# A change to a kernel

A Trainium2 kernel in raw Bass. Each change is traced through the code before it is run; then its result is given, and at the end why.

## The inputs

From the reference program:

~~~python
D_MODEL = 2048
BATCH = 1
SEQ = 1024
DEPTH = 1
DEC_BATCH = 8
DEC_SEQ = 16
PAST_LEN = 512
CHUNK = 64
QBLOCK = 128
D_ATTN = D_MODEL // 2
D_CONV = D_MODEL - D_ATTN
N_HEADS = 8
HEAD_DIM = D_ATTN // N_HEADS
N_KV_HEADS = 2
KV_GROUP = N_HEADS // N_KV_HEADS
KV_DIM = N_KV_HEADS * HEAD_DIM
N_IDX_HEADS = 16
IDX_DIM = 64
TOPK_MAX = 256
CONV_WIDTH = 3
RMS_EPS = 1e-6
SPLIT_SIZES = (D_ATTN, KV_DIM, KV_DIM, D_ATTN, N_IDX_HEADS * IDX_DIM, IDX_DIM, N_IDX_HEADS,
               D_CONV, D_CONV, D_CONV, D_CONV)
D_PROJ = 3 * D_ATTN + 2 * KV_DIM + N_IDX_HEADS * IDX_DIM + IDX_DIM + N_IDX_HEADS + D_CONV * 3
kernel_name = "hybrid_dsa_shortconv_stream_step"
_drawn_inputs = setup_inputs
def setup_inputs(seed: int = 0) -> dict:
    key = jax.random.key(seed)
    ks = jax.random.split(key, 12)
    f32 = jnp.float32
    return {
        "x_prompt": jax.random.normal(ks[0], (BATCH, SEQ, D_MODEL), f32),
        "x_sample": jax.random.normal(ks[1], (DEC_BATCH, DEC_SEQ, D_MODEL), f32),
        "cache_k": jax.random.normal(ks[2], (DEPTH, DEC_BATCH, PAST_LEN, N_KV_HEADS, HEAD_DIM), f32),
        "cache_v": jax.random.normal(ks[3], (DEPTH, DEC_BATCH, PAST_LEN, N_KV_HEADS, HEAD_DIM), f32),
        "cache_idx_k": jax.random.normal(ks[4], (DEPTH, DEC_BATCH, PAST_LEN, IDX_DIM), f32),
        "state_conv": jax.random.normal(ks[5], (DEPTH, DEC_BATCH, CONV_WIDTH - 1, D_CONV), f32),
        "g_pre": 1.0 + 0.05 * jax.random.normal(ks[6], (DEPTH, D_MODEL), f32),
        "w_in": jax.random.normal(ks[7], (DEPTH, D_MODEL, D_PROJ), f32) * D_MODEL ** -0.5,
        "w_conv": jax.random.normal(ks[8], (DEPTH, CONV_WIDTH, D_CONV), f32) * CONV_WIDTH ** -0.5,
        "w_out": jax.random.normal(ks[9], (DEPTH, D_MODEL, D_MODEL), f32) * D_MODEL ** -0.5,
        "g_post": 1.0 + 0.05 * jax.random.normal(ks[10], (DEPTH, D_MODEL), f32),
    }
def setup_inputs(seed=0):
    import zlib
    import numpy as np
    out = dict(_drawn_inputs(seed))
    spreads = {}
    factors = {}
    for name, (base, spread) in spreads.items():
        noise = np.random.default_rng([zlib.crc32(name.encode()), seed]).standard_normal(out[name].shape)
        drawn = base * np.exp(spread * noise) if base else spread * noise
        out[name] = __import__('jax').numpy.asarray(drawn.astype(out[name].dtype))
    for name, factor in factors.items():
        out[name] = (out[name] * factor).astype(out[name].dtype)
    return out
~~~

## The kernel

This version passes the check below. Parts that the changes do not touch are left out, as marked.

~~~python
from contextlib import ExitStack
import concourse.bass as bass
from concourse import mybir
F32 = mybir.dt.float32
F32R = mybir.dt.float32r
BF16 = mybir.dt.bfloat16
ALU = mybir.AluOpType
ACT = mybir.ActivationFunctionType
AX_X = mybir.AxisListType.X
P = 128
D = 2048
KT = D // P
SEQ, NB, NS = 1024, 8, 16
PAST = 512
T_A, T_B = 512 + NB * NS, 512
# ... lines 16 to 18 left out
TT = {"A": T_A // P, "B": T_B // P}
HD, IH, ID = 128, 16, 64
TOPK = 256
KEYS_S = PAST + NS
HALF_S = KEYS_S // 2
TOPK_S = min(TOPK, KEYS_S // 4)
PAD_S = -TOPK_S % 8
ROUNDS, ROUNDS_S = TOPK // 8, (TOPK_S + PAD_S) // 8
# ... lines 27 to 34 left out
_FIRST = ([("kiwi", 0, KI0)] + [("k", i, K0 + P * i) for i in range(2)] + [("v", i, V0 + P * i) for i in range(2)]
          + [("qi", i, QI0 + P * i) for i in range(8)] + [("q", i, Q0 + P * i) for i in range(8)])
_CONV = [t for c in range(8) for t in (("cg", c, CG0 + P * c), ("hc", c, HC0 + P * c),
# ... lines 38 to 44 stand in the diff
NT = len(TILES)
OUT_A, OUT_B = 2 * NP, 2 * NP + NO
PHASE_START = (0, NP, OUT_A, OUT_B)
PHASE_LAST = (NP - 1, OUT_A - 1, OUT_B - 1, NT - 1)
# ... lines 49 to 57 stand in the diff
EV_SPILLS = {}
TURN = {}
_c = [0, 0]
for _i, _t in enumerate(TILES):
    if _t[1] in BUFFERED:
        EV[_i] = len(EV)
        _c[EV[_i] % 2] += _t[1] in SPILLED
        EV_SPILLS[_i] = tuple(_c)
    if _t[1] in TURNED:
        TURN[_i] = len(TURN)
EV_TILE = {v: k for k, v in EV.items()}
def turned_before(n, group=None, kinds=TURNED):
# ... lines 70 to 75 stand in the diff
    return "A" if b < 4 else "B"
def pieces(b):
    n = P * (b + 1)
# ... lines 79 to 97 stand in the diff
    blocks = range(4) if group == "A" else range(4, 8)
    units = [(b, kv) for kv in range(2) for b in blocks]
    for i, (b, kv) in enumerate(units):
        if i == 0:
            out += [(("KK", group, 0), 2), (("QQ", *units[0]), 2)]
# ... lines 103 to 131 stand in the diff
    place([(("CHUNKS", 0), 1), (("CHUNKS", 1), 1), (("IK", "A"), 2)]
          + index_steps(2, US_A) + index_steps(3, US_A) + stream_index_steps(), 22, NP - 7)
    place([(("NX", i), 8) for i in range(5, 9)], NP - 6, NP - 1)
    softmax_b = softmax_steps("B", US_A)
    first = softmax_b[:3]
# ... lines 137 to 146 stand in the diff
TAIL = SLOTS * NT
SIDE = timetable()
ORDER = [s for slot in sorted(SIDE) for s in SIDE[slot]]
# ... lines 150 to 159 left out
    kind, n = step[0], NTH[step]
    same = [s for s in ORDER if s[0] == kind]
    before_it = ORDER[:POSITION[step]]
    if kind in ("KS", "QI") and n > 0:
# ... lines 164 to 173 left out
    if kind in ("IKS", "FIN") and n > 1:
# ... lines 175 to 183 left out
    kind = step[0]
# ... lines 185 to 188 left out
    group = step[1] if kind in ("IK", "KK", "VV") else group_of(step[1]) if kind in ("QI", "QQ") else "A"
# ... lines 190 to 201 left out
UNITS = sum(1 for s in ORDER if s[0] == "ZZ")
# ... lines 203 to 209 left out
def build(nc, x_prompt, x_sample, cache_k, cache_v, cache_idx_k, state_conv, g_pre, w_in, w_conv, w_out, g_post,
# ... lines 211 to 216 left out
    z_og = scratch("z_og", T_A, D)
    spill_to = {"q": z_q, "k": z_k, "kiwi": z_kiwi, "qi": z_qi, "ga": z_ga, "gb": z_mix[1024:D]}
    w_in_v = w_in[0].rearrange("(k p) e -> p k e", p=P)
    w_out_v = w_out[0].rearrange("(k p) e -> p k e", p=P)
# ... lines 221 to 227 left out
    with ExitStack() as ctx:
        def semaphores(names):
# ... lines 230 to 246 stand in the diff
            "z_dve")
        (sem_z_out, sem_qqs_ld, sem_ks_tr, sem_ks_cp, sem_ss_pe, sem_ss_max, sem_ss_nb, sem_ss_exp, sem_ss_norm,
         sem_ps_tr, sem_ps_cp, sem_pvs_pe, sem_vs_dve, sem_zs_out) = semaphores(
            "z_out qqs_ld ks_tr ks_cp ss_pe ss_max ss_nb ss_exp ss_norm ps_tr ps_cp pvs_pe vs_dve zs_out")
        (sem_o_ms, sem_o_rt, sem_o_rs, sem_fin, sem_fin_out, sem_dve_chain, sem_pool_chain) = semaphores(
            "o_ms o_rt o_rs fin fin_out dve_chain pool_chain")
        sem_w_ld = semaphore_ring("w_ld", RING)
        sem_evac = semaphore_ring("evac", 2)
        sem_ev_rdy = semaphore_ring("ev_rdy", 2)
        sem_ev_out = semaphore_ring("ev_out", 2)
        sem_nat_out = semaphore_ring("nat_out", 2)
# ... lines 258 to 265 left out
        def sb(name, shape, dt=F32, stack=ctx):
            return stack.enter_context(nc.sbuf_tensor(name, shape, dt))
        act_hi = sb("act_hi", [P, KT, T_A], F32R)
        act_lo = sb("act_lo", [P, KT, T_A], F32R)
        w_raw = sb("w_raw", [P, RING, KT // 2, P])
# ... lines 271 to 276 stand in the diff
        c_us = conv[:, 2440:2440 + NB * 18].rearrange("p (b t) -> p b t", b=NB)
        def z_place(g, k):
            ring, t = (4, 5)[g], (T_A, T_B)[g]
# ... lines 280 to 287 stand in the diff
        ident = sb("ident", [P, P])
        sel = sb("sel", [P, 112 + P])
        wcv = sb("wcv", [P, 3, 8])
        st = sb("st", [P, 8, 2 * NB])
# ... lines 292 to 298 stand in the diff
        x_stat = [[stat[:, 44 + 6 * u + i:45 + 6 * u + i] for i in range(4)] for u in range(2)]
        x_sums = [stat[:, 48 + 6 * u:50 + 6 * u] for u in range(2)]
        o_stat = [stat[:, 24 + 5 * i:29 + 5 * i] for i in range(4)]
        attention = ExitStack()
        F = sb("F", [P, 4096], F32, attention)
# ... lines 304 to 322 left out
        ikt, r_s = F[0:ID, 2560:2560 + KEYS_S], F[:, 3088:3088 + KEYS_S]
# ... lines 324 to 333 left out
        o_nat = sb("o_nat", [P, 4, D])
        fin_o = sb("fin_o", [P, 2, D])
# ... lines 336 to 341 stand in the diff
                return ps[:, a:a + 2, 0:T_A // 2], lambda t: t[:, 0:T_A].rearrange("p (a n) -> p a n", a=2)
            return ps[:, a, 0:T_B], lambda t: t[:, 0:T_B]
# ... lines 344 to 352 left out
        def _(sp):
            def spilled(group, kind, index):
                done = EV_SPILLS[tile_number(group, kind, index)]
                sp.wait_ge(sem_ev_out[0], 16 * done[0])
                sp.wait_ge(sem_ev_out[1], 16 * done[1])
            def load_weights(h):
# ... lines 359 to 373 stand in the diff
                    sp.wait_ge(sem_ik_lo, 1)
                    sp.wait_ge(sem_qi_lo, QI_A)
                rows = token_rows(x_prompt[0], xs, i)
                for c in range(2):
                    sp.dma_start(buf[c], rows[:, 1024 * c:1024 * (c + 1)]).then_inc(sem_x_ld[2 * slot + c], 16)
# ... lines 379 to 391 left out
            def spill(n):
                group, kind, index, _ = TILES[n]
                e, t, c = EV[n], TOKENS[group], COLUMN[group]
                sp.wait_ge(sem_ev_rdy[e % 2], e // 2 + 1)
                sp.dma_start(spill_to[kind][P * index:P * (index + 1), c:c + t], ev[:, e % 2, 0:t]
# ... lines 397 to 409 stand in the diff
                                   "v": (new_v_p[0, 0][:, index], new_v_s[0][:, :, index], P)}[kind]
                sp.dma_start(dst_p[rows].rearrange("(i p) d -> p i d", p=P), nat[:, 0:4, 0:w]
# ... lines 412 to 417 stand in the diff
                kind, n = step[0], NTH[step]
                if kind == "IK":
# ... lines 420 to 469 left out
                    sp.wait_ge(sem_ik_lo, 1 if group == "A" else 2)
# ... lines 471 to 531 left out
            def stores(step):
# ... lines 533 to 549 left out
                elif kind == "FIN":
                    i = step[1]
                    src = fin_o[:, i % 2] if i < 5 else o_nat[:, i - 5]
                    for c in range(2):
                        cut = slice(D // 2 * c, D // 2 * (c + 1))
                        sp.wait_ge(sem_fin, 2 * n + c + 1)
                        sp.dma_start(token_rows(y_prompt[0], ys, i)[:, cut], src[:, cut]).then_inc(sem_fin_out, 16)
            def load_final(i):
                sp.wait_ge(sem_z_out, 16 * UNITS)
                sp.wait_ge(sem_z_lo, 2 * KT)
# ... lines 560 to 566 stand in the diff
            sp.dma_start(gbc[:], g_pre[0:1, :].broadcast_to([P, D])).then_inc(sem_g_ld, 16)
# ... lines 568 to 580 left out
            for slot in range(TAIL + 1):
# ... lines 582 to 599 left out
                if n and s == 2 and TILES[n - 1][1] in SPILLED:
# ... lines 601 to 606 stand in the diff
                if slot == SLOTS * (OUT_A + 2):
                    sp.wait_ge(sem_hc_rdy, 16)
                    for c in range(8):
                        part = slice(P * c, P * c + P)
# ... lines 611 to 617 left out
            for step in SIDE[TAIL]:
# ... lines 619 to 624 stand in the diff
            sp.wait_ge(sem_z_out, 16 * UNITS)
            sp.wait_ge(sem_zs_out, 16)
            spilled("B", "ga", 7)
        @block.gpsimd
        def _(pool):
# ... lines 630 to 659 left out
        def _(pe):
# ... lines 661 to 680 left out
            def gemm(n, s):
                group = TILES[n][0]
                count = 2 if group == "A" else 1
                w = TOKENS[group] // count
                bank = 2 * (n % 2)
                if s == 0:
                    pe.wait_ge(sem_evac[n % 2], n // 2)
                steps, views = range(PER * s, PER * (s + 1)), range(count)
                if n == 0:
                    steps, views = range(2 * PER * (s % 4), 2 * PER * (s % 4 + 1)), (s // 4,)
                if s % 4 == 0 or n == 0:
                    pe.wait_ge(sem_w_lo, 2 * n + steps[0] // 8 + 1)
                if n == 0:
                    pe.wait_ge(sem_x_lo, 12 if s < 4 else NX_A)
# ... lines 695 to 702 stand in the diff
                            for x in views:
                                last = nc.tensor.matmul(ps[:, bank + x, 0:w], wt[:, r, k % 8], a[:, k, w * x:w * (x + 1)],
                                                        start=(k == 0 and wt is w_hi and a is act_hi),
# ... lines 706 to 713 stand in the diff
                for i in range(TT[TILES[n][0]]):
                    last = transpose(ps[:, a + i // 4, P * (i % 4):P * (i % 4) + P], ev[:, e % 2, P * i:P * i + P])
# ... lines 716 to 721 stand in the diff
                                                start=(i == 0), stop=(i == len(operands) - 1))
                return last
            def index_step(step):
                kind, n = step[0], NTH[step]
                if kind == "HEAD":
                    _, b, hp = step
                    pe.wait_ge(sem_ik_lo, NTH["IK", group_of(b)] + 1)
                    pe.wait_ge(sem_qi_lo, NTH["QI", b, hp // 4] + 1)
# ... lines 730 to 746 left out
                elif kind == "HS":
                    _, b, j = step
                    pe.wait_ge(sem_iks_cp, b + 1)
                    pe.wait_ge(sem_qs_ld, 16 * 25)
                    pe.wait_ge(sem_hs_r, n)
                    for x in range(2):
                        lhs = qs_v[:, b, 8 * j:8 * j + 8].rearrange("p h q -> p (h q)")
                        last = nc.tensor.matmul(ps[:, 4 + x, 0:HALF_S], lhs, ikt[:, HALF_S * x:HALF_S * (x + 1)],
# ... lines 755 to 765 stand in the diff
                for i, (lhs, rhs) in enumerate(((v_hi, pt_hi), (v_hi, pt_lo), (v_lo, pt_hi))):
                    last = nc.tensor.matmul(ps[:, 4, :], lhs[:, P * j:P * j + P], rhs[:, p % 2],
                                            start=(j == 0 and i == 0), stop=(j == count - 1 and i == 2))
                last.then_inc(sem_pv_pe, 1)
            def softmax_step(step):
# ... lines 771 to 775 left out
                    pe.wait_ge(sem_kk_lo, NTH["KK", group_of(b), kv] + 1)
                    pe.wait_ge(sem_s_max, max(n - 1, 0))
                    pe.wait_ge(sem_z_dve, u)
                    pe.wait_ge(sem_pt_lo, before(step, "PT"))
# ... lines 780 to 827 left out
                elif kind == "VS":
# ... lines 829 to 832 left out
                    for kv in range(2):
                        for t in range(5):
                            r = P if t < 4 else NS
                            v = (vs[:, t] if t < 4 else vs_new)[:, P * kv:P * kv + P]
                            last = nc.tensor.matmul(ps[:, 6, 64 * kv:64 * kv + 64], v,
                                                    pts[0:r, t, 64 * kv:64 * kv + 64], start=(t == 0), stop=(t == 4))
                    last.then_inc(sem_pvs_pe, 1)
            pe.wait_ge(sem_const, 1)
            for m in range(12):
# ... lines 842 to 848 stand in the diff
                if n and s == 1 and TILES[n - 1][1] in TURNED:
                    turn(n - 1)
                if n == NP - 1 and s % 2:
                    for i in range(4):
                        norm_unit(NX_A + 2 * (s - 1) + i)
# ... lines 854 to 860 stand in the diff
                return nc.scalar.activation(out, in_, ACT.Copy)
            def split_high(h):
                if h < 2 * NT:
                    act.wait_ge(sem_w_ld[h % RING], 16 * (h // RING + 1))
                    act.wait_ge(sem_gemm, max(h - RING + 1, 0))
                    copy(w_hi[:, h % RING], w_raw[:, h % RING]).then_inc(sem_w_hi, 1)
# ... lines 867 to 879 left out
            def unit_high(m):
# ... lines 881 to 883 left out
                if m >= NX_A:
                    passed(0, 4 * j + 3)
                copy(act_hi[:, 4 * j:4 * j + 4, t:t + P], ps[:, 4 + m % 4].rearrange("p (r t) -> p r t", r=4)
# ... lines 887 to 893 stand in the diff
                else:
                    act.wait_ge(sem_passed, 6 * phase + s + 1 - (s > 3))
            def z_high(g, k):
                m, t = k + KT * g, TOKENS["AB"[g]]
                passed(1 + g, k)
                place, loaded, count = z_place(g, k)
                act.wait_ge(loaded, count)
                copy(act_hi[:, k, 0:t], place).then_inc(sem_z_hi, 1)
            def evacuate(n):
# ... lines 903 to 906 left out
                if kind in BUFFERED and kind != "gb":
# ... lines 908 to 914 left out
                    if kind not in TURNED:
                        act.wait_ge(sem_ev_rdy[e % 2], e // 2 + 1)
                        act.sem_inc(sem_evac[n % 2], 1)
                elif kind == "cg":
                    act.wait_ge(sem_hc_rdy, c)
                    copy(like(c_cg), src).then_inc(sem_cg_rdy, 1)
                    act.wait_ge(sem_cg_rdy, c + 1)
                    act.sem_inc(sem_evac[n % 2], 1)
                elif kind == "gb":
                    act.wait_ge(sem_gb_used, c)
# ... lines 925 to 941 stand in the diff
                    w = 512 if step[1] == "A" else 1024
                    act.wait_ge(sem_ik_ld, 32 if step[1] == "A" else 96)
# ... lines 944 to 946 left out
                elif kind == "QI":
                    act.wait_ge(sem_qi_ld, 32 * (n + 1))
                    act.wait_ge(sem_head_pe, 2 * before(step, "HEAD"))
# ... lines 950 to 952 left out
                elif kind == "HEAD":
                    for odd in range(2):
                        act.wait_ge(sem_head_pe, 2 * n + 1 + odd)
                        v, _ = score_view(4 + 2 * odd, step[1])
                        nc.scalar.activation(v, v, ACT.Relu, scale=(ID * IH * 1.0) ** -0.5).then_inc(sem_relu, 1)
                elif kind == "IKS":
                    b = step[1]
                    act.wait_ge(sem_iks_tr, b + 1)
                    act.wait_ge(sem_hs_pe, 2 * b)
                    if b == 0:
# ... lines 963 to 968 stand in the diff
                    w = 512 if step[1] == "A" else 1024
# ... lines 970 to 976 left out
                    act.wait_ge(sem_pv_pe, before(step, "PT"))
# ... lines 978 to 1040 left out
            for slot in range(TAIL + SLOTS):
                n, s = divmod(slot, SLOTS)
                if n and s == 0:
# ... lines 1044 to 1051 stand in the diff
                if slot < TAIL:
                    for step in SIDE.get(slot, ()):
                        index_step(step)
                        softmax_step(step)
                        root_step(step)
# ... lines 1057 to 1066 stand in the diff
            chain = [0]
            def link(ins):
# ... lines 1069 to 1103 left out
            def z_low(g, k):
                m, t = k + KT * g, TOKENS["AB"[g]]
                dve.wait_ge(sem_z_hi, m + 1)
                low(act_lo[:, k, 0:t], z_place(g, k)[0], act_hi[:, k, 0:t]).then_inc(sem_z_lo, 1)
# ... lines 1108 to 1151 left out
            def conv_gate(n):
                group, _, c, _ = TILES[n]
                t, e = TOKENS[group], EV[n]
                dve.wait_ge(sem_gb_silu, c + 8 * (group == "B") + 1)
                out, turned = ev_free(e)
                dve.wait_ge(sem_ev_out[e % 2], out)
                dve.wait_ge(sem_nat_pe, turned)
# ... lines 1159 to 1161 left out
                dve.sem_inc(sem_gb_used, 1)
            def turned_out(n):
                group, kind, index, _ = TILES[n]
# ... lines 1165 to 1185 stand in the diff
                if kind == "kiwi":
                    w0 = 0 if group == "A" else 5
# ... lines 1188 to 1193 stand in the diff
                    w = 512 if step[1] == "A" else 1024
                    dve.wait_ge(sem_ik_hi, n + 1)
                    low(keys_lo[:, 0:w], raw[:, 0:w], keys_hi[:, 0:w]).then_inc(sem_ik_lo, 1)
                elif kind == "QI":
                    dve.wait_ge(sem_qi_hi, n + 1)
                    cut = (slice(64, 128), slice(1024 * step[2], 1024 * step[2] + 1024))
                    low(qv[cut], qraw[64:128, :], qv[cut]).then_inc(sem_qi_lo, 1)
# ... lines 1201 to 1216 left out
                elif kind == "TK":
# ... lines 1218 to 1222 left out
                        dve.wait_ge(sem_isum, 2 * before(step, "HEAD"))
# ... lines 1224 to 1227 left out
                    if last_rounds(step):
# ... lines 1229 to 1231 left out
                        dve.sem_inc(sem_mask, 1)
                elif kind == "CHUNKS":
                    w = P * (step[1] + 1)
                    dve.wait_ge(sem_mask_out, 16 * MASKS.index(step[1]))
                    link(nc.vector.memset(msk[:, 0, 0:w], 0.0))
                    link(nc.vector.memset(msk[0:64, 0, w - 64:w], NEG_MASK))
# ... lines 1238 to 1249 stand in the diff
            def divide(b, h, n):
                dve.wait_ge(sem_s_exp, n + 1)
                link(nc.vector.reciprocal(rs[:, h:h + 1], sm[:, h:h + 1]))
                p = p_all[:, h, 0:P * (b + 1)]
                nc.vector.tensor_scalar(p, p, rs[:, h:h + 1], None, ALU.mult).then_inc(sem_s_norm, 1)
# ... lines 1255 to 1272 left out
                        dve.wait_ge(sem_pt_pe, before(step, "PT"))
                        dve.wait_ge(sem_x_read, 9)
                        dve.wait_ge(sem_pvs_pe, before(step, "VS"))
                    v, like = score_view(4 + 2 * (h % 2), b)
                    nc.vector.tensor_tensor_reduce(out=like(p_all[:, h]), in0=v, in1=like(msk[:, NTH["QQ", b, kv] % 2]),
                                                   scale=1.0, scalar=-3.0e38, op0=ALU.add, op1=ALU.max,
                                                   accum_out=mx[:, h:h + 1]).then_inc(sem_s_max, 1)
# ... lines 1280 to 1291 left out
                    dve.wait_ge(sem_pv_pe, before(step, "PT"))
# ... lines 1293 to 1314 left out
                                            ).then_inc(sem_vs_dve, 1)
            def final_step(step):
# ... lines 1317 to 1323 stand in the diff
                    dve.wait_ge(sem_o_rt, n + 1)
                    link(inverse_root(o_stat))
# ... lines 1326 to 1345 left out
            for slot in range(TAIL + SLOTS):
# ... lines 1347 to 1351 left out
                if n and s == 1 and TILES[n - 1][1] == "gb":
# ... lines 1353 to 1358 stand in the diff
                if slot < TAIL:
                    for step in SIDE.get(slot, ()):
                        index_step(step)
                        softmax_step(step)
                        final_step(step)
# ... lines 1364 to 1373 stand in the diff
def final_slot(i):
# ... lines 1375 to 1394 left out
~~~

## The check

Each version is built for the chip and then run in the instruction-level simulator with its race detector on. The run must end, and the outputs must be finite and agree with the reference within bounds. A version can fail by a data race, a semaphore race, a deadlock, NaN or inf, wrong values, a read of memory that it has not written, or a refusal by the build. The simulator fills memory that was never written with NaN and refuses most reads of bytes that still belong to an earlier tile.

## Change 1, to the kernel above

~~~diff
--- before.py
+++ after.py
@@ -38,7 +38,8 @@
                                        ("bg", c, BG0 + P * c), ("gb", c, GB0 + P * c))]
 _GATE = [("ga", i, GA0 + P * i) for i in range(8)]
 PROJ = {"A": _FIRST + _CONV + _GATE, "B": _FIRST + _GATE[:6] + _CONV + _GATE[6:]}
-OUTP = [("o", i, P * i) for i in range(KT)]
+OUTP = [("o", i, 2 * P * (i // 2)) for i in range(KT)]
+OW, PAIRS = 2 * P, KT // 2
 NP, NO = len(PROJ["A"]), len(OUTP)
 TILES = ([("A", *t) for t in PROJ["A"]] + [("B", *t) for t in PROJ["B"]]
          + [("A", *t) for t in OUTP] + [("B", *t) for t in OUTP])
@@ -49,9 +50,9 @@
 SLOTS = 8
 PER = KT // SLOTS
 RING = 3
-TURNED = ("kiwi", "k", "v", "o")
+TURNED = ("kiwi", "k", "v")
 SPILLED = ("kiwi", "k", "qi", "q", "ga", "gb")
-BUFFERED = SPILLED + ("v", "o")
+BUFFERED = SPILLED + ("v",)
 def tile_number(group, kind, index):
     return next(n for n, t in enumerate(TILES) if t[:3] == (group, kind, index))
 EV = {}
@@ -70,6 +71,14 @@
     return sum(1 for x in TURN if x < n and TILES[x][1] in kinds and group in (None, TILES[x][0]))
 def block_column(b):
     return P * b + (P if b >= 4 else 0)
+def z_pieces(slot):
+    n, s = divmod(slot, SLOTS)
+    if n == PHASE_LAST[1]:
+        return [(0, 2 * s), (0, 2 * s + 1)]
+    late = [(1, k) for k in (0, 1, 2, 3, 4, 5, 6, 7)]
+    if n == PHASE_LAST[2]:
+        return late[2 * s:2 * s + 2] if s < 4 else [(1, 8 + s - 4)]
+    return [(1, 12 + s)] if n == PHASE_LAST[2] + 1 and s < 4 else []
 def mask_half(b):
     return int(b != "s" and b >= 4)
 def group_of(b):
@@ -79,19 +88,19 @@
     k = 1 if n <= 512 else 2
     return k, n // k
 US_A, US_B = 1.63, 1.30
-IKW, PAUSE = 3, 0
-TKF, FA, FB, FS = 1.1, 1.0, 1.2, 1.0
+W = dict(top=1.1, head=1.15, first=2, keys=3, s=0.6, norm=1, pt=1.4, zz=1.5, hs=2.5, iks=2, sa=1.0, sb=1.2, streams=1.0,
+         ks=2, ss=2, ps=1.5, start=1.5, at=0, nx=0)
 def index_steps(b, us):
     n = P * (b + 1)
     out = [(("QI", b, 0), 1)]
     for hp in range(IH // 2):
-        out += [(("HEAD", b, hp), (2 * (n + 60) / 960 * 1.15 + 0.3) / us)] + ([(("QI", b, 1), 0)] if hp == 2 else [])
-    out[-1] = (out[-1][0], out[-1][1] + 2 / us)
-    return out + [(("TK", b, r), TKF * 2 * 2 * (n + 190) / 960 / us) for r in range(0, ROUNDS, 2)]
+        out += [(("HEAD", b, hp), (2 * (n + 60) / 960 * W["head"] + 0.3) / us)] + ([(("QI", b, 1), 0)] if hp == 2 else [])
+    out[-1] = (out[-1][0], out[-1][1] + W["first"] / us)
+    return out + [(("TK", b, r), W["top"] * 2 * 2 * (n + 190) / 960 / us) for r in range(0, ROUNDS, 2)]
 def stream_index_steps():
     out = [(("QS",), 2)]
     for b in range(NB):
-        out += [(("IKS", b), 2), (("HS", b, 0), 2), (("SEL", b, 0), 0), (("HS", b, 1), 2), (("SEL", b, 1), 0)]
+        out += [(("IKS", b), W["iks"]), (("HS", b, 0), 1.5), (("HS", b, 1), W["hs"]), (("SEL", b), 0)]
     return out + [(("ISCS",), 1)] + [(("TK", "s", r), 2) for r in range(0, ROUNDS_S, 2)]
 def softmax_steps(group, us):
     out = []
@@ -103,29 +112,27 @@
         if b == blocks[0]:
             out += [(("VV", group, kv), 1)]
         n = P * (b + 1)
-        out += [(("S", b, kv, h), ((n + 60) / 960 + n / 1920 + 0.6) / us) for h in range(4)]
-        out += [(("NRM", b, kv), (1 + n / 1000) / us), (("PT", b, kv, 0), 1.4 / us)]
+        out += [(("S", b, kv, h), ((n + 60) / 960 + n / 1920 + W["s"]) / us) for h in range(4)]
+        out += [(("NRM", b, kv), (W["norm"] + n / 1000) / us), (("PT", b, kv, 0), W["pt"] / us)]
         if i + 1 < len(units):
             if b == blocks[-1]:
                 out += [(("KK", group, 1), 0)]
             out += [(("QQ", *units[i + 1]), 0)]
-        out += [(("PT", b, kv, j), 1.4 / us) for j in range(1, b + 1)]
-        out += [(("ZZ", b, kv), 1.5 / us)]
+        out += [(("PT", b, kv, j), W["pt"] / us) for j in range(1, b + 1)]
+        out += [(("ZZ", b, kv), W["zz"] / us)]
     return out
 def stream_softmax_steps():
     out = [(("QQS",), 1), (("KS", 0), 3)]
     for b in range(NB):
-        out += [(("SS", b), 2)] + ([(("KS", b + 1), 2)] if b + 1 < NB else []) + [(("PS", b), 1.5), (("VS", b), 1)]
+        out += [(("SS", b), W["ss"])] + ([(("KS", b + 1), W["ks"])] if b + 1 < NB else []) + [(("PS", b), W["ps"]), (("VS", b), 1)]
     return out + [(("ZS",), 1)]
 PLACED = [0]
 def timetable():
     side = {}
-    def place(steps, tile, end, pause=0):
+    def place(steps, tile, end):
         at = float(SLOTS * tile)
         at = max(at, float(PLACED[0]))
         for step, width in steps:
-            if SLOTS * pause <= at < SLOTS * (pause + 1):
-                at = SLOTS * (pause + 1)
             side.setdefault(min(int(at), SLOTS * end - 1), []).append(step)
             at += width
         PLACED[0] = at
@@ -137,10 +144,10 @@
     softmax_b = softmax_b[3:]
     cut = [s[0] for s in softmax_b].index(("ZZ", 7, 0)) + 1
     early = [s for s in softmax_b[:cut] if s[0] not in (("KK", "B", 1), ("QQ", 4, 1))]
-    place([(s, FA * w) for s, w in softmax_steps("A", US_B)] + [(s, FS * w) for s, w in stream_softmax_steps()], NP + 1.5, NP + 22)
-    place([(("IK", "B"), IKW)] + [s for b in range(4, 7) for s in index_steps(b, US_B)]
-          + index_steps(7, US_B)[:12] + [(s, 0) for s, _ in first] + index_steps(7, US_B)[12:] + [(s, w * FB) for s, w in early], NP + 17, 2 * NP + 3, PAUSE)
-    place([(("KK", "B", 1), 2), (("QQ", 4, 1), 2)] + [(s, w * FB) for s, w in softmax_b[cut:]], 2 * NP + 1.7, OUT_B - 1)
+    place([(s, W["sa"] * w) for s, w in softmax_steps("A", US_B)] + [(s, W["streams"] * w) for s, w in stream_softmax_steps()], NP + W["start"], NP + 22)
+    place([(("IK", "B"), W["keys"])] + [s for b in range(4, 7) for s in index_steps(b, US_B)]
+          + index_steps(7, US_B)[:12] + [(s, 0) for s, _ in first] + index_steps(7, US_B)[12:] + [(s, w * W["sb"]) for s, w in early], NP + 17, 2 * NP + 3)
+    place([(("KK", "B", 1), 2), (("QQ", 4, 1), 2)] + [(s, w * W["sb"]) for s, w in softmax_b[cut:]], 2 * NP + 1.7, OUT_B - 1)
     place([(("RMS", "A"), 3)] + [(("FIN", i), 16) for i in range(5)], OUT_B + 1, OUT_B + 14)
     side[TAIL] = [("RMS", "B")] + [("FIN", i) for i in range(5, 9)]
     return side
@@ -230,17 +237,17 @@
             return tuple(ctx.enter_context(nc.semaphore(name)) for name in names.split())
         def semaphore_ring(name, k):
             return [ctx.enter_context(nc.semaphore(f"{name}{i}")) for i in range(k)]
-        (sem_w_hi, sem_w_lo, sem_gemm, sem_passed, sem_nat_pe, sem_nat_cp, sem_nat_sq, sem_cg_rdy, sem_hc_rdy,
+        (sem_w_hi, sem_w_lo, sem_gemm, sem_passed, sem_nat_pe, sem_nat_cp, sem_nat_sq, sem_o_cp, sem_og_out, sem_cg_rdy, sem_hc_rdy,
          sem_gb_silu, sem_gb_used, sem_const, sem_wcv_ld, sem_st_ld, sem_g_ld) = semaphores(
-            "w_hi w_lo gemm passed nat_pe nat_cp nat_sq cg_rdy hc_rdy gb_silu gb_used const wcv_ld st_ld g_ld")
+            "w_hi w_lo gemm passed nat_pe nat_cp nat_sq o_cp og_out cg_rdy hc_rdy gb_silu gb_used const wcv_ld st_ld g_ld")
         (sem_x_ssq, sem_x_ms, sem_x_rt, sem_x_rs, sem_x_sc, sem_x_rdy, sem_x_half, sem_x_read, sem_x_tr, sem_x_hi, sem_x_lo, sem_cs_out, sem_z_hi,
          sem_z_lo) = semaphores(
             "x_ssq x_ms x_rt x_rs x_sc x_rdy x_half x_read x_tr x_hi x_lo cs_out z_hi z_lo")
         (sem_ik_ld, sem_ik_hi, sem_ik_lo, sem_qi_ld, sem_qi_hi, sem_qi_lo, sem_head_pe, sem_relu, sem_isum, sem_mask,
          sem_mask_out) = semaphores(
             "ik_ld ik_hi ik_lo qi_ld qi_hi qi_lo head_pe relu isum mask mask_out")
-        (sem_qs_ld, sem_iks_tr, sem_iks_cp, sem_hs_pe, sem_hs_r, sem_sel_pe, sem_iscs) = semaphores(
-            "qs_ld iks_tr iks_cp hs_pe hs_r sel_pe iscs")
+        (sem_qs_ld, sem_iks_tr, sem_iks_cp, sem_hs_pe, sem_hs_relu, sem_hs_r, sem_sel_pe, sem_iscs) = semaphores(
+            "qs_ld iks_tr iks_cp hs_pe hs_relu hs_r sel_pe iscs")
         (sem_kk_ld, sem_kk_hi, sem_kk_lo, sem_vv_ld, sem_vv_hi, sem_vv_lo, sem_qq_hi, sem_qq_lo, sem_s_pe, sem_s_max,
          sem_s_nb, sem_s_exp, sem_s_norm, sem_pt_pe, sem_pt_hi, sem_pt_lo, sem_pv_pe, sem_z_dve) = semaphores(
             "kk_ld kk_hi kk_lo vv_ld vv_hi vv_lo qq_hi qq_lo s_pe s_max s_nb s_exp s_norm pt_pe pt_hi pt_lo pv_pe "
@@ -271,6 +278,7 @@
         w_hi = sb("w_hi", [P, RING, KT // 2, P], F32R)
         w_lo = sb("w_lo", [P, RING, KT // 2, P], F32R)
         ev = sb("ev", [P, 2, T_A])
+        o_stage = ev[:].rearrange("p u t -> p (u t)").rearrange("p (i d) -> p i d", d=OW)
         conv = sb("conv", [P, 3072])
         c_cg, c_y, c_g = conv[:, 0:T_A], conv[:, T_A:2 * T_A], conv[:, 2 * T_A:3 * T_A]
         c_up = conv[:, 1920:1920 + 514]
@@ -280,8 +288,8 @@
             r = k % ring
             return conv[:, t * r:t * (r + 1)], sem_z_ld[r], 16 * (k // ring + 1 + (KT // 4 if g and r < 4 else 0))
         x_junk = [conv[:, 2048 + 512 * i:2560 + 512 * i].bitcast(BF16) for i in range(2)]
-        o_junk = [conv[:, 2592 + 64 * i:2656 + 64 * i].bitcast(BF16) for i in range(5)]
         nat = sb("nat", [P, 5, P])
+        o_junk = [nat[:, i].bitcast(BF16) for i in range(5)]
         gbc = sb("gbc", [P, D])
         wi_nat = sb("wi_nat", [P, 9, IH])
         wicol = sb("wicol", [P, 2, NB])
@@ -292,7 +300,7 @@
         cs = sb("cs", [P, 8, 2 + 2 * NB])
         u_prev = sb("u_prev", [P, 8, 2])
         top8 = sb("top8", [P, 8])
-        o_ssq = sb("o_ssq", [P, 5, KT])
+        o_ssq = sb("o_ssq", [P, 5, PAIRS])
         stat = sb("stat", [P, 64])
         mx, nb_, sm, rs = (stat[:, 4 * i:4 * i + 4] for i in range(4))
         mx_s, nb_s, sm_s, rs_s = (stat[:, 16 + i:17 + i] for i in range(4))
@@ -336,6 +344,12 @@
         fin_x = sb("fin_x", [P, 2, D])
         ps = ctx.enter_context(nc.psum_tensor("ps", [P, 8, 512], F32))
         block = ctx.enter_context(nc.Block())
+        def out_weights(w, h):
+            return w[:, h % RING].rearrange("p k e -> p (k e)").rearrange("p (k e) -> p k e", e=OW)
+        def bank_use(pair, i):
+            return (3 * pair if pair < PAIRS else 3 * PAIRS + 2 * (pair - PAIRS)) + i // 2
+        def out_place(pair, i):
+            return ps[:, bank_use(pair, i) % 4, OW * (i % 2):OW * (i % 2 + 1)]
         def tile_view(n):
             a = 2 * (n % 2)
             if TILES[n][0] == "A":
@@ -359,15 +373,18 @@
                 if h < 2 * NT:
                     sp.wait_ge(sem_w_lo, max(h - RING + 1, 0))
                     _, kind, _, col = TILES[h // 2]
-                    src = (w_out_v if kind == "o" else w_in_v)[:, KT // 2 * (h % 2):KT // 2 * (h % 2 + 1), col:col + P]
-                    sp.dma_start(w_raw[:, h % RING], src).then_inc(sem_w_ld[h % RING], 16)
+                    dst, src = w_raw[:, h % RING], w_in_v[:, KT // 2 * (h % 2):KT // 2 * (h % 2 + 1), col:col + P]
+                    if kind == "o":
+                        q = h % 4
+                        dst, src = out_weights(w_raw, h), w_out_v[:, KT // 4 * q:KT // 4 * (q + 1), col:col + OW]
+                    sp.dma_start(dst, src).then_inc(sem_w_ld[h % RING], 16)
             def load_x(i):
                 buf = xh[i % 5 % 4] if i < 5 else xh[i - 5]
                 slot = i % 5 % 4 if i < 5 else i - 5
                 if i == 4:
                     sp.wait_ge(sem_x_read, 1)
                 if i in (5, 6):
-                    sp.wait_ge(sem_sel_pe, 2 * NB)
+                    sp.wait_ge(sem_sel_pe, NB)
                 if i == 7:
                     sp.wait_ge(sem_gb_used, 8)
                 if i == 8:
@@ -397,13 +414,7 @@
                              ).then_inc(sem_ev_out[e % 2], 16)
             def store_turned(n):
                 group, kind, index, _ = TILES[n]
-                if kind == "o" and group == "B":
-                    return
                 sp.wait_ge(sem_nat_cp, TURN[n] + 1)
-                if kind == "o":
-                    sp.dma_start(z_og[:, P * index:P * (index + 1)].rearrange("(i p) d -> p i d", p=P), nat[:]
-                                 ).then_inc(sem_nat_out[0], 16)
-                    return
                 rows = slice(0, 512) if group == "A" else slice(512, 1024)
                 dst_p, dst_s, w = {"kiwi": (new_ik_p[0, 0], new_ik_s[0], ID),
                                    "k": (new_k_p[0, 0][:, index], new_k_s[0][:, :, index], P),
@@ -412,6 +423,10 @@
                              ).then_inc(sem_nat_out[0], 16)
                 if group == "A":
                     sp.dma_start(dst_s.rearrange("b t d -> (b t) d"), nat[:, 4, 0:w]).then_inc(sem_nat_out[1], 16)
+            def store_product(n):
+                c = TILES[n][3]
+                sp.wait_ge(sem_o_cp, bank_use(TILES[n][2] // 2, 4) + 1)
+                sp.dma_start(z_og[:, c:c + OW].rearrange("(i p) d -> p i d", p=P), o_stage).then_inc(sem_og_out, 16)
             def key_columns(z, group):
                 return [z[:, 0:512]] if group == "A" else [z[:, 0:512], z[:, T_A:T_A + 512]]
             def index_loads(step):
@@ -560,7 +575,7 @@
                 sp.wait_ge(sem_fin, 2 * min(max(i - 1, 0), 5))
                 sp.wait_ge(sem_fin_out, 32 * (max(i - 1, 0) if i < 5 else i - 3 if i > 6 else 0))
                 if i < 5:
-                    sp.wait_ge(sem_nat_out[0], 16 * turned_before(OUT_B))
+                    sp.wait_ge(sem_og_out, 16 * PAIRS)
                     sp.dma_start(fin_o[:, i % 2], z_og[P * i:P * (i + 1)]).then_inc(sem_fx_ld[final_slot(i)], 16)
                 sp.dma_start(residual(i), token_rows(x_prompt[0], xs, i)).then_inc(sem_fx_ld[final_slot(i)], 16)
             load_x(0)
@@ -601,6 +616,8 @@
                     spill(n - 1)
                 if n and s == 4 and TILES[n - 1][1] in TURNED:
                     store_turned(n - 1)
+                if OUT_A < n <= OUT_B and s == 2 and TILES[n - 1][2] % 2:
+                    store_product(n - 1)
                 if slot == SLOTS * NP + 16:
                     sp.wait_ge(sem_x_rdy, 9)
                     sp.dma_start(gbc[:], g_post[0:1, :].broadcast_to([P, D])).then_inc(sem_g_ld, 16)
@@ -619,6 +636,7 @@
                 stores(step)
             sp.wait_ge(sem_cs_out, 16 * 16)
             sp.wait_ge(sem_fin_out, 32 * 9)
+            sp.wait_ge(sem_og_out, 16 * PAIRS)
             sp.wait_ge(sem_nat_out[0], 16 * turned_before(OUT_B))
             sp.wait_ge(sem_nat_out[1], 16 * turned_before(NP))
             sp.wait_ge(sem_mask_out, 16 * len(MASKS))
@@ -695,8 +713,6 @@
                 for k in steps:
                     if n == NP and k % 4 == 0:
                         pe.wait_ge(sem_x_lo, NX_A + k + 4)
-                    if n in (OUT_A, OUT_B):
-                        pe.wait_ge(sem_z_lo, k + 1 + KT * (n == OUT_B))
                     r = (2 * n + k // 8) % RING
                     for wt, parts in ((w_hi, (act_hi, act_lo)), (w_lo, (act_hi,))):
                         for a in parts:
@@ -706,8 +722,31 @@
                                                         stop=(k == KT - 1 and wt is w_lo))
                 if s % 4 == 3 and n or n == 0 and s in (5, 7):
                     last.then_inc(sem_gemm, 1)
-                elif n in PHASE_LAST[:3]:
+                elif n in PHASE_LAST[:2]:
                     last.then_inc(sem_passed, 1)
+            def out_gemm(n, s):
+                group, _, index, _ = TILES[n]
+                tiles, pair = TT[group], index // 2 + PAIRS * (group == "B")
+                quarter, h = 2 * (index % 2) + s // 4, 2 * n + s // 4
+                if s % 4 == 0:
+                    pe.wait_ge(sem_w_lo, h + 1)
+                units = [(k, i) for j in range(0, tiles, 2) for k in range(4) for i in range(j, min(j + 2, tiles))]
+                for x, (k, i) in enumerate(units[tiles * (s % 4):tiles * (s % 4 + 1)]):
+                    kk = 4 * quarter + k
+                    use = bank_use(pair, i)
+                    if kk == 0 and i % 2 == 0:
+                        if use < 4:
+                            pe.wait_ge(sem_evac[use // 2], NP)
+                        pe.wait_ge(sem_nat_sq, max(use - 3, 0))
+                    if pair % PAIRS == 0 and i == 0:
+                        pe.wait_ge(sem_z_lo, kk + 1 + KT * (group == "B"))
+                    z = slice(P * i, P * (i + 1))
+                    opens, closes = i % 2 == 0, i % 2 == 1 or i == tiles - 1
+                    for part, (a, wt) in enumerate(((act_hi, w_hi), (act_lo, w_hi), (act_hi, w_lo))):
+                        last = nc.tensor.matmul(out_place(pair, i), a[:, kk, z], out_weights(wt, h)[:, k],
+                                                start=(kk == 0 and part == 0 and opens), stop=(kk == KT - 1 and part == 2 and closes))
+                if s % 4 == 3:
+                    last.then_inc(sem_gemm, 1)
             def turn(n):
                 e, a = EV[n], 2 * (n % 2)
                 pe.wait_ge(sem_ev_rdy[e % 2], e // 2 + 1)
@@ -716,6 +755,7 @@
                 last.then_inc(sem_nat_pe, 1)
             def score_product(b, bank, operands):
                 k, c = pieces(b)
+                c = max(c, 2 * P)
                 for x in range(k):
                     for i, (lhs, rhs) in enumerate(operands):
                         last = nc.tensor.matmul(ps[:, bank + x, 0:c], lhs, rhs[:, c * x:c * (x + 1)],
@@ -755,11 +795,11 @@
                                                 start=True, stop=True)
                     last.then_inc(sem_hs_pe, 1)
                 elif kind == "SEL":
-                    _, b, j = step
-                    pe.wait_ge(sem_hs_r, n + 1)
+                    b = step[1]
+                    pe.wait_ge(sem_hs_r, 2 * (b + 1))
                     for x in range(2):
                         last = nc.tensor.matmul(ps[:, 6 + x, 0:HALF_S], sel[:, 112 - NS * b:112 - NS * b + P],
-                                                r_s[:, HALF_S * x:HALF_S * (x + 1)], start=(n == 0), stop=(n == 2 * NB - 1))
+                                                r_s[:, HALF_S * x:HALF_S * (x + 1)], start=(b == 0), stop=(b == NB - 1))
                     last.then_inc(sem_sel_pe, 1)
             def value_product(p, j, count):
                 pe.wait_ge(sem_pt_lo, p + 1)
@@ -842,7 +882,10 @@
                 norm_unit(m)
             for slot in range(TAIL):
                 n, s = divmod(slot, SLOTS)
-                gemm(n, s)
+                if TILES[n][1] == "o":
+                    out_gemm(n, s)
+                else:
+                    gemm(n, s)
                 if slot < 4:
                     norm_unit(12 + 2 * s)
                     norm_unit(13 + 2 * s)
@@ -854,7 +897,6 @@
                 for step in SIDE.get(slot, ()):
                     index_step(step)
                     softmax_step(step)
-            turn(NT - 1)
         @block.scalar
         def _(act):
             def copy(out, in_):
@@ -887,7 +929,9 @@
                      ).then_inc(sem_x_hi, 1)
             def passed(phase, k):
                 s = k // PER
-                if s == SLOTS - 1:
+                if phase == 2:
+                    act.wait_ge(sem_gemm, 2 * PHASE_LAST[2] + max(k // 4 - 1, 0))
+                elif s == SLOTS - 1:
                     act.wait_ge(sem_gemm, 2 * PHASE_LAST[phase] + 2)
                 elif s == 3:
                     act.wait_ge(sem_gemm, 2 * PHASE_LAST[phase] + 1)
@@ -925,17 +969,21 @@
                     nc.scalar.activation(like(c_g), src, ACT.Silu).then_inc(sem_gb_silu, 1)
                     act.wait_ge(sem_gb_silu, c + 1)
                     act.sem_inc(sem_evac[n % 2], 1)
-            def turned_squares(n):
-                a = 2 * (n % 2)
-                act.wait_ge(sem_nat_cp, TURN[n] + 1)
-                if TILES[n][:3] == ("B", "o", 0):
+            def product_squares(n):
+                group, _, index, _ = TILES[n]
+                pair = index // 2 + PAIRS * (group == "B")
+                act.wait_ge(sem_nat_sq, bank_use(pair, 0))
+                if pair == 0:
+                    act.wait_ge(sem_nat_out[0], 16 * turned_before(NT))
+                    act.wait_ge(sem_nat_out[1], 16 * turned_before(NP))
+                if pair == PAIRS:
                     act.wait_ge(sem_o_ms, 1)
-                for i in range(TT[TILES[n][0]]):
-                    last = nc.scalar.activation(o_junk[i], ps[:, a + i // 4, P * (i % 4):P * (i % 4) + P], ACT.Square,
-                                                accum_out=o_ssq[:, i, TILES[n][2]:TILES[n][2] + 1])
-                last.then_inc(sem_nat_sq, 1)
-                act.wait_ge(sem_nat_sq, TURN[n] - TURN[OUT_A] + 1)
-                act.sem_inc(sem_evac[n % 2], 1)
+                for i in range(TT[group]):
+                    act.wait_ge(sem_o_cp, bank_use(pair, i) + 1)
+                    last = nc.scalar.activation(o_junk[i], out_place(pair, i), ACT.Square,
+                                                accum_out=o_ssq[:, i, index // 2:index // 2 + 1])
+                    if i % 2 or i == TT[group] - 1:
+                        last.then_inc(sem_nat_sq, 1)
             def index_step(step):
                 kind, n = step[0], NTH[step]
                 if kind == "IK":
@@ -963,6 +1011,9 @@
                         act.wait_ge(sem_qs_ld, 16 * 25)
                     copy(ikt[:, PAST:KEYS_S], ik_new[:, NS * b:NS * (b + 1)])
                     copy(ikt[:, 0:PAST], ps[0:ID, 4, :]).then_inc(sem_iks_cp, 1)
+                elif kind == "HS" and step[2] == 1:
+                    act.wait_ge(sem_hs_pe, n + 1)
+                    nc.scalar.activation(ps[:, 4:6, 0:HALF_S], ps[:, 4:6, 0:HALF_S], ACT.Relu).then_inc(sem_hs_relu, 1)
             def softmax_step(step):
                 kind, n = step[0], NTH[step]
                 if kind == "KK":
@@ -1044,8 +1095,8 @@
                     evacuate(n - 1)
                 if n < NT and s in (0, 4):
                     split_high(2 * n + s // 4 + RING - 1)
-                if n and s == 2 and TILES[n - 1][1] == "o":
-                    turned_squares(n - 1)
+                if n and s == 0 and TILES[n - 1][1] == "o" and TILES[n - 1][2] % 2:
+                    product_squares(n - 1)
                 if n == NP - 1 and s % 2:
                     for i in range(4):
                         unit_high(NX_A + 2 * (s - 1) + i)
@@ -1057,10 +1108,8 @@
                         if step[0] == "NX":
                             squares(step[1])
                             root(step[1])
-                for g in range(2):
-                    if n == PHASE_LAST[1 + g]:
-                        z_high(g, 2 * s)
-                        z_high(g, 2 * s + 1)
+                for g, k in z_pieces(slot):
+                    z_high(g, k)
             root_step(("RMS", "B"))
         @block.vector
         def _(dve):
@@ -1165,21 +1214,8 @@
                 m, a, k = TURN[n], 2 * (n % 2), TT[TILES[n][0]]
                 dve.wait_ge(sem_nat_pe, m + 1)
                 first = ps[:, a].rearrange("p (i d) -> p i d", i=4)
-                if (group, kind) != ("B", "o"):
-                    dve.wait_ge(sem_nat_out[0], 16 * m)
-                    dve.wait_ge(sem_nat_out[1], 16 * turned_before(n, "A", TURNED[:3]))
-                if kind == "o":
-                    if n == OUT_A:
-                        dve.wait_ge(sem_g_ld, 32)
-                    if n == OUT_B:
-                        dve.wait_ge(sem_z_out, 16 * UNITS)
-                    g = gbc[:, P * index:P * (index + 1)]
-                    if group == "A":
-                        nc.vector.tensor_tensor(nat[:, 4], ps[:, a + 1, 0:P], g, ALU.mult)
-                    out = nat[:, 0:4] if group == "A" else o_nat[:, :, P * index:P * (index + 1)]
-                    nc.vector.tensor_tensor(out, first, g.unsqueeze(1).broadcast_to([P, 4, P]), ALU.mult
-                                            ).then_inc(sem_nat_cp, 1)
-                    return
+                dve.wait_ge(sem_nat_out[0], 16 * m)
+                dve.wait_ge(sem_nat_out[1], 16 * turned_before(n, "A"))
                 if k == 5:
                     nc.vector.tensor_copy(nat[:, 4], ps[:, a + 1, 0:P])
                 link(nc.vector.tensor_copy(nat[:, 0:4], first))
@@ -1188,6 +1224,24 @@
                     link(nc.vector.tensor_copy(wi_nat[:, w0:w0 + k], nat[:, 0:k, ID:ID + IH]))
                 dve.sem_inc(sem_nat_cp, 1)
                 dve.sem_inc(sem_evac[n % 2], 1)
+            def product_out(n):
+                group, _, index, c = TILES[n]
+                pair = index // 2 + PAIRS * (group == "B")
+                dve.wait_ge(sem_gemm, 2 * n + 2)
+                if pair == 0:
+                    dve.wait_ge(sem_g_ld, 32)
+                    dve.wait_ge(sem_ev_out[0], 16 * EV_SPILLS[max(EV)][0])
+                    dve.wait_ge(sem_ev_out[1], 16 * EV_SPILLS[max(EV)][1])
+                    dve.wait_ge(sem_nat_pe, len(TURN))
+                if group == "A":
+                    dve.wait_ge(sem_og_out, 16 * pair)
+                if pair == PAIRS:
+                    dve.wait_ge(sem_z_out, 16 * UNITS)
+                for i in range(TT[group]):
+                    out = o_stage[:, i] if group == "A" else o_nat[:, i, c:c + OW]
+                    last = nc.vector.tensor_tensor(out, out_place(pair, i), gbc[:, c:c + OW], ALU.mult)
+                    if i % 2 or i == TT[group] - 1:
+                        last.then_inc(sem_o_cp, 1)
             def index_step(step):
                 kind, n = step[0], NTH[step]
                 if kind == "IK":
@@ -1238,12 +1292,18 @@
                     dve.sem_inc(sem_mask, 1)
                 elif kind == "HS":
                     _, b, j = step
-                    dve.wait_ge(sem_hs_pe, n + 1)
-                    dve.wait_ge(sem_sel_pe, n)
-                    nc.vector.tensor_scalar(r_s.rearrange("p (a n) -> p a n", a=2), ps[:, 4:6, 0:HALF_S], 0.0,
-                                            wicol[:, j, b:b + 1], ALU.max, ALU.mult).then_inc(sem_hs_r, 1)
+                    out, v, wi = r_s.rearrange("p (a n) -> p a n", a=2), ps[:, 4:6, 0:HALF_S], wicol[:, j, b:b + 1]
+                    if j == 0:
+                        dve.wait_ge(sem_hs_pe, n + 1)
+                        dve.wait_ge(sem_sel_pe, b)
+                        nc.vector.tensor_scalar(out, v, 0.0, wi, ALU.max, ALU.mult).then_inc(sem_hs_r, 1)
+                    else:
+                        dve.wait_ge(sem_hs_relu, b + 1)
+                        dve.wait_ge(sem_hs_r, n)
+                        nc.vector.scalar_tensor_tensor(out=out, in0=v, scalar=wi, in1=out, op0=ALU.mult, op1=ALU.add
+                                                       ).then_inc(sem_hs_r, 1)
                 elif kind == "ISCS":
-                    dve.wait_ge(sem_sel_pe, 2 * NB)
+                    dve.wait_ge(sem_sel_pe, NB)
                     nc.vector.memset(isc[:, KEYS_S:KEYS_S + PAD_S], 3.0e38)
                     nc.vector.tensor_copy(isc[:, 0:KEYS_S].rearrange("p (a n) -> p a n", a=2), ps[:, 6:8, 0:HALF_S]
                                           ).then_inc(sem_iscs, 1)
@@ -1317,7 +1377,7 @@
                 kind, n = step[0], NTH[step]
                 if kind == "RMS":
                     k = TT[step[1]]
-                    dve.wait_ge(sem_nat_sq, KT * (n + 1))
+                    dve.wait_ge(sem_nat_sq, bank_use(PAIRS * (n + 1), 0))
                     dve.wait_ge(sem_fin, 10 * n)
                     link(nc.vector.tensor_reduce(o_stat[0][:, 0:k], o_ssq[:, 0:k, :], AX_X, ALU.add))
                     nc.vector.tensor_scalar(o_stat[1], o_stat[0], 1.0 / D, EPS, ALU.mult, ALU.add).then_inc(sem_o_ms, 1)
@@ -1353,6 +1413,8 @@
                     conv_gate(n - 1)
                 if n and s == 2 and TILES[n - 1][1] in TURNED:
                     turned_out(n - 1)
+                if n and s == 0 and TILES[n - 1][1] == "o" and TILES[n - 1][2] % 2:
+                    product_out(n - 1)
                 if n == NP - 1 and s % 2:
                     for i in range(4):
                         unit_low(NX_A + 2 * (s - 1) + i)
@@ -1364,10 +1426,8 @@
                         if step[0] == "NX":
                             mean_square(step[1])
                             normalise_x(step[1])
-                for g in range(2):
-                    if n == PHASE_LAST[1 + g]:
-                        z_low(g, 2 * s)
-                        z_low(g, 2 * s + 1)
+                for g, k in z_pieces(slot):
+                    z_low(g, k)
             for step in SIDE[TAIL]:
                 final_step(step)
 FIN_LOADS = [32 * (i // 2 + 1) if i < 5 else 16 for i in range(9)]
~~~

### Trace

1. Hunks in order.
- `OUTP` columns go in steps of 256, with `OW` and `PAIRS` = 8. "o" leaves `TURNED` and `BUFFERED`. `z_pieces` is new. Widths move into `W`, and `SEL` becomes one step per b.
- New semaphores: `o_cp`, `og_out`, `hs_relu`. `o_stage` views `ev`, `o_junk` moves to `nat`, `o_ssq` becomes [P,5,8].
- `out_weights`, `bank_use`, `out_place` (banks 0-3), the weight DMA, `store_product`, `load_final` waits.
- PE: `out_gemm`, `score_product` width, `SEL` once per b, last `turn` removed.
- ACT: `passed` phase 2, `product_squares`, ReLU in PSUM for `HS` j=1. DVE: `product_out`, `HS` sum, `RMS` counts, z pieces.

2. Timetable. Old `IKW, PAUSE = 3, 0`, `FA` 1.0, `FB` 1.2 and `FS` 1.0 equal the new W entries. With pause 0 the removed branch covered only `at` < 8, which no placement in those calls reaches. Each stream took 2+2+2 = 6 and now takes 2+1.5+2.5 = 6. The order stays IKS, HS0, HS1, SEL.

3. Weights. `q = h % 4` must agree with `quarter = 2*(index%2)+s//4`. OUT_A = 2·NP is even and OUT_B = 2·NP+16 is even, so h = 2n+s//4 gives h%4 = 2·(index%2)+s//4. `out_weights` folds 8×128 = 1024 elements into 4×256, and the DMA brings four k rows of 256 columns at `col` = 256·(index//2). All four quarters of a pair use the same columns, so shape and content agree.

4. Coverage of the products. Group A has 20 units a half tile, five a slot: s=0 runs (k0,i0),(k0,i1),(k1,i0),(k1,i1),(k2,i0); i=2,3 take units 8-15 and i=4 takes 16-19. Group B has 16 units, four a slot. Stationary is [128 d, 128 tokens], moving [128 d, 256], output [128 tokens, 256], which is 1 KiB in a bank.

5. Two accumulations share one bank: does the start of one wipe the other? `start` needs kk == 0, part == 0 and `opens` (i even). For i=0 it clears the bank's bits. i=1 begins afterwards at k0 without start, finds its columns clear and overwrites; later parts add. The Trainium skill's PSUM page gives exactly this idiom: first_mm only on the first matmul in the bank, disjoint columns. For i=4 the group both opens and closes alone.

6. Bank reuse. A pair p<8 uses 3p..3p+2; pair 8 starts at 24, pair 15 ends at 39. Pair 0 takes banks 0,1,2 and waits `sem_evac[use // 2], NP`; 2·NP tiles put NP increments on each parity. Pair 1 takes use 3 (bank 3, evac[1]) then use 4, bank 0, with nat_sq ≥ 1. Use 25 waits 22, and use 21 was in bank 1. ACT raises nat_sq once per use, after waiting o_cp ≥ use+1, so it also covers the DVE read. The same wait keeps ACT off a bank DVE is reading.

7. Counts. DVE raises o_cp 3 times per A pair and 2 per B pair: 24+16 = 40. `RMS` A waits bank_use(8,0) = 24, and B waits bank_use(16,0) = 40. Both agree.

8. Can this loop block? At slot (n,0) after a pair, DVE waits gemm 2(n-1)+2 = 2n, all of the pair. PE meanwhile needs w_lo for the next halves; the ACT `split_high` stands before `product_squares`. The GpSimd counterpart lies in left-out lines. PE's first reuse wait is at s=1 of the next pair, by which time these calls need only finished work.

9. `o_stage` over `ev`: 2·640 = 1280 = 5·256. Does anyone still use `ev`? Pair 0 waits both `sem_ev_out` rings for the last buffered tile's spills and `sem_nat_pe, len(TURN)` for the PE reads of kiwi, k and v. "o" no longer enters the evacuation branch for BUFFERED kinds. Later pairs wait `sem_og_out, 16 * pair`. The store waits o_cp ≥ 3p+3, and only one is in flight, so 16·p is unambiguous. SP issues at n = OUT_A+2,…,OUT_B, eight stores; `load_final` waits 16·8.

10. `o_junk` in `nat`: 128 fp32 are 256 bf16. The first pair waits every `nat_out` of both rings. Is the DVE read of `nat` for `wi_nat` ordered? It is linked before nat_cp, which precedes that store. Reuse by the next pair waits nat_sq. `o_ssq` for B waits `sem_o_ms, 1`, raised after the A reduction at OUT_B+1; pair 8's squares stand at OUT_B+2.

11. `act_hi` overwritten by z of group B. Tile OUT_B-1 covers kk 8-15, and its predecessor kk 0-7. k<8 waits gemm 2(OUT_B-1); k 8-11 one more; k 12-15 two more. Each matches the last reader. `z_pieces` gives 0..7 in s 0-3, 8..11 in s 4-7, 12..15 at OUT_B s 0-3: sixteen pieces in order. PE waits z_lo kk+1+16 at i == 0 of pair 8, and i=0 is first for every k. kk 12-15 are read only in tile OUT_B+1.

12. SP and the delayed z. `load_final` waits z_lo 32, now met at OUT_B s=3, and og_out 128, whose last store is at OUT_B s=2. Its slot is left out. The former version had to place it after the s=4 store it waited on (`store_turned(n - 1)` at OUT_B), so it falls beyond both. A z load of k=15 in a ring of five needs piece 10, at s=6 of OUT_B-1. That needs no later SP work, for its weights come well ahead.

13. B output: `o_nat[:, i, c:c + OW]` is written after `sem_z_out, 16 * UNITS`, later than before. FIN reads follow nat_sq 40, which implies o_cp 40. One PSUM operand per DVE instruction, fp32 to SBUF, is legal. `gbc` keeps its g_ld 32.

14. Streams. HS n = 2b+j. DVE j=0 waits hs_pe 2b+1 and sel_pe b, then writes r_s; PE j=1 waits hs_r 2b+1; ACT waits hs_pe 2b+2, applies ReLU in banks 4,5; DVE waits hs_relu b+1 and hs_r 2b+1 and adds `v*wi` to r_s; SEL waits hs_r 2b+2. For b=7: 14,15,16, sel_pe reaches 8 = NB, as `ISCS` and `load_x` wait. Selection is a linear sum, so adding before SEL gives the same value. The combined op has one PSUM tensor. Does another waiter keep the old total 16 for sel_pe? None is printed, and the left-out lines are not guessed at.

15. `score_product` with b=0 now reads 256 key columns. `w = 512` for group A in both IK and KK, so those columns are written; the bank holds 512, and consumers read their 128. The operand expressions are left out.

16. Removed waits: evac increments for "o" had only the gemm as waiter, and `passed` phase 2 no longer uses sem_passed. The end of SP waits og_out.

17. Forecast: no fault stands. The riskiest access is z group B overwriting `act_hi` while group A's last pair runs, closed by `2 * PHASE_LAST[2] + max(k // 4 - 1, 0)`. Shared banks are closed by `opens`. Remaining doubt is in left-out waits on sel_pe and SP's load slots.

Verdict before the run: it passes the check (chance of passing: 84 in 100).

### Result

The version passed the check.

## Why change 1 passed

A near version failed with a data race:

~~~text
PsumBankConflict: PSUM bank conflict (core 0): DVE READ(ps) and the earlier PE WRITE(ps) both use PSUM bank 2, partitions 0-31, and nothing orders them: the earlier instruction is PE instruction #10364 and engine DVE is only synchronized with PE instructions through #10343.
Prior Instruction I-13998 :  PE Matmult out=[dt.float32@ps_set+1280:[[4096, 128], [1, 256]]] in=[dt.float32r@w_lo_set+2560:[[3072, 128], [1, 256]], dt.float32r@act_hi_set+1280:[[10240, 128], [1, 128]]] start_tensor_calc=False stop_tensor_calc=False tile_size=(128, 128) tile_position=(0, 0) 
[cut]
~~~

From that version to this one (the hunks that bear on the fault; 2 others are left out):

~~~diff
--- before.py
+++ after.py
@@ -347,9 +347,8 @@
         def out_weights(w, h):
             return w[:, h % RING].rearrange("p k e -> p (k e)").rearrange("p (k e) -> p k e", e=OW)
-        def out_half(pair, i):
-            return ((TT["A"] if pair < PAIRS else TT["B"]) * pair + i) % 8
+        def bank_use(pair, i):
+            return (3 * pair if pair < PAIRS else 3 * PAIRS + 2 * (pair - PAIRS)) + i // 2
         def out_place(pair, i):
-            half = out_half(pair, i)
-            return ps[:, half // 2, OW * (half % 2):OW * (half % 2 + 1)]
+            return ps[:, bank_use(pair, i) % 4, OW * (i % 2):OW * (i % 2 + 1)]
         def tile_view(n):
             a = 2 * (n % 2)
@@ -732,18 +731,16 @@
                 if s % 4 == 0:
                     pe.wait_ge(sem_w_lo, h + 1)
-                if quarter == 0 and s == 0:
-                    pe.wait_ge(sem_evac[0], NP)
-                    pe.wait_ge(sem_nat_sq, max(pair - 1, 0))
-                units = ([(k, i) for k in range(4) for i in range(3)] + [(k, i) for k in range(4) for i in range(3, tiles)])
+                units = [(k, i) for j in range(0, tiles, 2) for k in range(4) for i in range(j, min(j + 2, tiles))]
                 for x, (k, i) in enumerate(units[tiles * (s % 4):tiles * (s % 4 + 1)]):
                     kk = 4 * quarter + k
-                    if quarter == 0 and k == 0 and i == 3:
-                        pe.wait_ge(sem_evac[1], NP)
-                        pe.wait_ge(sem_nat_sq, pair)
+                    use = bank_use(pair, i)
+                    if kk == 0 and i % 2 == 0:
+                        if use < 4:
+                            pe.wait_ge(sem_evac[use // 2], NP)
+                        pe.wait_ge(sem_nat_sq, max(use - 3, 0))
                     if pair % PAIRS == 0 and i == 0:
                         pe.wait_ge(sem_z_lo, kk + 1 + KT * (group == "B"))
                     z = slice(P * i, P * (i + 1))
-                    opens = i == 0 or out_half(pair, i) % 2 == 0
-                    closes = i == tiles - 1 or out_half(pair, i) % 2 == 1
+                    opens, closes = i % 2 == 0, i % 2 == 1 or i == tiles - 1
                     for part, (a, wt) in enumerate(((act_hi, w_hi), (act_lo, w_hi), (act_hi, w_lo))):
                         last = nc.tensor.matmul(out_place(pair, i), a[:, kk, z], out_weights(wt, h)[:, k],
@@ -976,6 +973,5 @@
                 group, _, index, _ = TILES[n]
                 pair = index // 2 + PAIRS * (group == "B")
-                act.wait_ge(sem_o_cp, pair + 1)
-                act.wait_ge(sem_nat_sq, pair)
+                act.wait_ge(sem_nat_sq, bank_use(pair, 0))
                 if pair == 0:
                     act.wait_ge(sem_nat_out[0], 16 * turned_before(NT))
@@ -984,7 +980,9 @@
                     act.wait_ge(sem_o_ms, 1)
                 for i in range(TT[group]):
+                    act.wait_ge(sem_o_cp, bank_use(pair, i) + 1)
                     last = nc.scalar.activation(o_junk[i], out_place(pair, i), ACT.Square,
                                                 accum_out=o_ssq[:, i, index // 2:index // 2 + 1])
-                last.then_inc(sem_nat_sq, 1)
+                    if i % 2 or i == TT[group] - 1:
+                        last.then_inc(sem_nat_sq, 1)
             def index_step(step):
                 kind, n = step[0], NTH[step]
@@ -1243,5 +1241,6 @@
                     out = o_stage[:, i] if group == "A" else o_nat[:, i, c:c + OW]
                     last = nc.vector.tensor_tensor(out, out_place(pair, i), gbc[:, c:c + OW], ALU.mult)
-                last.then_inc(sem_o_cp, 1)
+                    if i % 2 or i == TT[group] - 1:
+                        last.then_inc(sem_o_cp, 1)
             def index_step(step):
                 kind, n = step[0], NTH[step]
~~~

The riskiest place is a PSUM bank whose halves belong to different products. PE may fill one half while DVE or ACT still reads the other. This version gives each pair whole banks: `+ i // 2` with `bank_use(pair, i) % 4`. Group A pairs take three banks, so i=4 has one to itself. A bank is reopened after `pe.wait_ge(sem_nat_sq, max(use - 3, 0))`. ACT raises that count only after waiting `bank_use(pair, i) + 1` on `sem_o_cp`, so it covers both readers.

The near version packed halves: `pair + i) % 8`. Pair 0 ended in half 4, the first half of bank 2. Pair 1 began in half 5, the second half of bank 2, after `max(pair - 1, 0)`, which is 0. The message's PE write at `ps_set+1280` is 2·512+256, bank 2's second half. `act_hi_set+1280` is 2·640, so k 2 of token tile 0, and among A pairs only pair 1 puts i=0 in half 5. The DVE read is not printed. It is likely pair 0's i=4.

The deciding rule is in the message (same bank and partitions, unordered) and in the Trainium skill's PSUM page, which guards by bank and quadrant rather than address.

On a chip. No chip run of this version is shown, and a pass in the simulator leaves that open.

The trace in hindsight. The forecast was right. Step 6 decided it: 25 waits 22 with use 21 in bank 1, recounted, and one wait covering both readers.

Step 8 is false where it says "PE's first reuse wait is at s=1 of the next pair". That holds for pair 1 (use 4). Pair 2 already waits at s=0, where use 6 needs `sem_nat_sq` 3, pair 0's full count. In group B only pair 8 waits on the pair just before, at s=2 (use 25 needs 22). From pair 9 on the waits reach two pairs back (use 27 needs 24, the end of pair 7). Each count comes from work already issued, so the conclusion stands.

Step 2 is false where it says "The order stays IKS, HS0, HS1, SEL": the old order was IKS, HS0, SEL0, HS1, SEL1, and the change drops the selection between the two HS steps. Step 14 traced the new order correctly, so the verdict did not suffer.

Step 17 ranked the `act_hi` overwrite first, while the near run broke on shared banks, which steps 5 and 6 had closed.

Steps 8, 12, 14 and 15 rested partly on left-out lines, step 12 on an inference from the old order. The pass settles these doubts for the simulator only.

To carry over. When matmul outputs are packed in half banks and rotated through PSUM, list which products share each bank and check that the wait before the first write covers every reader of the whole bank, including the other half.
